# A change to a kernel

A Trainium2 kernel in Tile for eight cores. Each change is traced through the code before it is run; then its result is given, and at the end why.

## The inputs

From the reference program:

~~~python
D_MODEL = 1024
BATCH = 1
SEQ = 512
DEPTH = 1
MIX_WIDTH = D_MODEL
CONV_WIDTH = MIX_WIDTH // 2
CONV_GROUPS = 8
CONV_K = 3
HGRN_WIDTH = MIX_WIDTH - CONV_WIDTH
HGRN_HEAD_DIM = 128
HGRN_HEADS = HGRN_WIDTH // HGRN_HEAD_DIM
CHUNK = 64
IN_COLS = 3 * CONV_WIDTH + 4 * HGRN_WIDTH
N_MEM = 256
MEM_HEADS = 4
MEM_HEAD_DIM = D_MODEL // MEM_HEADS
PEER_HEADS = 8
PEER_N_KEYS = 128
PEER_N_EXPERTS = PEER_N_KEYS * PEER_N_KEYS
PEER_DK = 128
PEER_TOPK = 16
PEER_BLOCK = 128
EPS = 1e-6
kernel_name = "hymba_conv_hgrn2_memxattn_peer"
_drawn_inputs = setup_float32
def setup_float32(seed: int = 0) -> dict:
    key = jax.random.key(0)
    ks = jax.random.split(key, 24)
    f32 = jnp.float32
    L, D = DEPTH, D_MODEL
    def nrm(k, shape, scale):
        return jax.random.normal(k, shape, f32) * scale
    def gain(k, shape):
        return 1.0 + 0.02 * jax.random.normal(k, shape, f32)
    return {
        "x": jax.random.normal(ks[0], (BATCH, SEQ, D), f32),
        "mem": jax.random.normal(ks[1], (BATCH, N_MEM, D), f32),
        "mix_norm_w": gain(ks[2], (L, D)),
        "w_in": nrm(ks[3], (L, D, IN_COLS), D ** -0.5),
        "conv_w": nrm(ks[4], (L, CONV_K, CONV_WIDTH), CONV_K ** -0.5),
        "conv_norm_w": gain(ks[5], (L, CONV_WIDTH)),
        "hgrn_lb_logits": 0.1 * jax.random.normal(ks[6], (L + 1, HGRN_WIDTH), f32),
        "hgrn_norm_w": gain(ks[7], (L, HGRN_WIDTH)),
        "w_out": nrm(ks[8], (L, MIX_WIDTH, D), MIX_WIDTH ** -0.5),
        "xattn_norm_w": gain(ks[9], (L, D)),
        "mem_norm_w": gain(ks[10], (L, D)),
        "wq_mem": nrm(ks[11], (L, D, D), D ** -0.5),
        "wkv_mem": nrm(ks[12], (L, D, 2 * D), D ** -0.5),
        "wo_mem": nrm(ks[13], (L, D, D), D ** -0.5),
        "ffn_norm_w": gain(ks[14], (L, D)),
        "peer_w_query": nrm(ks[15], (L, D, PEER_HEADS * 2 * PEER_DK), D ** -0.5),
        "peer_sub_keys": nrm(ks[16], (L, PEER_HEADS, 2, PEER_N_KEYS, PEER_DK), PEER_DK ** -0.5),
        "peer_down": nrm(ks[17], (L, PEER_N_EXPERTS, D), D ** -0.5),
        "peer_up": nrm(ks[18], (L, PEER_N_EXPERTS, D), 0.5),
        "final_norm_w": gain(ks[19], (D,)),
    }
def setup_float32(seed=0):
    import zlib
    import numpy as np
    out = dict(_drawn_inputs(seed))
    spreads = {}
    factors = {'hgrn_lb_logits': 4.178,
     'hgrn_norm_w': 3.102,
     'xattn_norm_w': 6.272,
     'mem_norm_w': 5.1,
     'final_norm_w': 8.062,
     'ffn_norm_w': 7.712}
    for name, (base, spread) in spreads.items():
        noise = np.random.default_rng([zlib.crc32(name.encode()), seed]).standard_normal(out[name].shape)
        drawn = base * np.exp(spread * noise) if base else spread * noise
        out[name] = __import__('jax').numpy.asarray(drawn.astype(out[name].dtype))
    for name, factor in factors.items():
        out[name] = (out[name] * factor).astype(out[name].dtype)
    return out
def setup_inputs():
    return {k: jnp.asarray(v).astype(jnp.bfloat16) for k, v in setup_float32(0).items()}
~~~

## The kernel

This version passes the check below. Parts that the changes do not touch are left out, as marked.

~~~python
from concourse import mybir
import concourse.bass as bass
from concourse.masks import make_identity
AF = mybir.ActivationFunctionType
ALU = mybir.AluOpType
AX = mybir.AxisListType
BF = mybir.dt.bfloat16
F32 = mybir.dt.float32
F32R = mybir.dt.float32r
F16 = mybir.dt.float16
I32 = mybir.dt.int32
ALL8 = ("core_a", "core_b", "hbm")
GROUPS = [list(range(8))]
EPS = 1e-6
SEGS = [(0, 1, 16), (1, 1, 8), (2, 2, 5), (4, 4, 3), (8, 8, 1)]
NC2 = sum(a * b for _, a, b in SEGS)
NRS = 2
def input_shard_spec():
    return {
        "hgrn_lb_logits": (None, ("core_a", "core_b")),
        "conv_w": (None, None, ALL8),
        "conv_norm_w": (None, ALL8),
        "hgrn_norm_w": (None, ALL8),
        "peer_w_query": (None, None, ALL8),
        "peer_sub_keys": (None, ALL8, None, None, None),
        "peer_down": (None, ALL8, None),
        "peer_up": (None, ALL8, None),
    }
def bx(ap, axis, n):
    sh = list(ap.shape)
    sh[axis] = n
    return ap.broadcast_to(sh)
def bc(ap, axis, n):
    return bx(ap.unsqueeze(axis), axis, n)
def kernel(tc, ins, outs):
# ... lines 36 to 40 left out
    hs = slice(64, 128)
    with tc.sbuf_pool(name="fix", bufs=1) as fix, tc.psum_pool(name="psp", bufs=8) as psp:
        def ps(name):
            return psp.tile([128, 512], F32, name=name, tag="ps")
        downT = fix.tile([128, 8, 2048], BF, name="downT")
        wqy = fix.tile([128, 8, 256], BF, name="wqy")
        keysT = fix.tile([128, 2, 128], BF, name="keysT")
        idf = fix.tile([128, 128], F32, name="idf")
        idb = fix.tile([128, 128], BF, name="idb")
        idh = fix.tile([128, 128], F16, name="idh")
        ones_b = fix.tile([128, 128], BF, name="ones_b")
        epst = fix.tile([128, 1], F32, name="epst")
        vecT = fix.tile([128, 38], F32, name="vecT")
        keys = fix.tile([128, 2, 128], BF, name="keys")
        x2 = fix.tile([128, 8, 64], F32, name="x2")
        xT = fix.tile([128, 8, 512], BF, name="xT", tag="xT")
        kv = fix.tile([128, 512], F16, name="kv")
        mr = fix.tile([128, 258], F32, name="mr")
        r2g = fix.tile([128, 8, 64], F16, name="r2g")
        ymv = fix.tile([128, 8, 64], F32, name="ymv")
        yms = fix.tile([16, 64], F32R, name="yms")
# ... lines 62 to 66 left out
        eps256 = fix.tile([128, 1], F32, name="eps256")
        nc.vector.memset(eps256[:], EPS / 256.0)
        def rsqrt_into(out, in_, scale, tmp):
            nc.scalar.activation(out=tmp, in_=in_, func=AF.Ln, scale=scale, bias=epst[0 : in_.shape[0], :] if in_.start_partition() == 0 else epst[64:128, :])
            nc.scalar.activation(out=out, in_=tmp, func=AF.Exp, scale=-0.5)
        def warm(n, src):
            t = ps("warm")
            for _ in range(n):
                nc.tensor.matmul(t[:], lhsT=ones_b[:], rhs=src, start=True, stop=True)
        wpool_cm = tc.sbuf_pool(name="wts", bufs=1)
        wpool = wpool_cm.__enter__()
        wout = wpool.tile([128, 8, 1024], BF, name="wout")
        wq = wpool.tile([128, 8, 1024], BF, name="wq")
        wo = wpool.tile([128, 8, 1024], BF, name="wo")
        kvg = wpool.tile([128, 8, 512], F16, name="kvg")
        xo = wpool.tile([128, 8, 64], BF, name="xo")
        ms = tc.manual_schedule(engines={mybir.EngineType.PE, mybir.EngineType.Activation, mybir.EngineType.DVE, mybir.EngineType.Pool})
        ms.__enter__()
        with tc.sbuf_pool(name="p1", bufs=1) as p1:
            for k in range(0, 8, 4):
                nc.sync.dma_start_transpose(out=xT[:, k : k + 4, :], in_=x[:, k * 128 : (k + 4) * 128])
            vmix = p1.tile([8, 128], BF, name="vmix")
            nc.scalar.dma_start(out=vmix[:], in_=ins["mix_norm_w"][0].rearrange("(k p) -> k p", p=128))
            win = p1.tile([128, 8, 576], BF, name="win")
            wv_ = w_in.rearrange("(k p) n -> p k n", p=128)
            def ld(dst, off, n, eng=nc.sync):
                eng.dma_start(out=win[:, :, dst : dst + n], in_=wv_[:, :, bass.ds(off, n)])
            ld(192, head_off + 2048, 128, nc.scalar)
            vec = p1.tile([6, 128], BF, name="vec")
# ... lines 96 to 105 left out
            vecb = p1.tile([24, 128], BF, name="vecb")
            for i, nm in enumerate(("xattn_norm_w", "mem_norm_w", "ffn_norm_w")):
                nc.sync.dma_start(out=vecb[8 * i : 8 * i + 8, :], in_=ins[nm][0].rearrange("(k p) -> k p", p=128))
            memT = p1.tile([128, 8, 256], BF, name="memT")
            nc.sync.dma_start_transpose(out=memT[:], in_=mem)
            wkvt = p1.tile([128, 8, 256], BF, name="wkvt")
            nc.sync.dma_start(out=wkvt[:], in_=wkv.rearrange("(k p) n -> p k n", p=128)[:, :, bass.ds(pid * 256, 256)])
            LR = downT[:, 0:2, :].rearrange("p a b -> p (a b)").bitcast(F16)
# ... lines 114 to 116 left out
            ysq = p1.tile([128, 512], BF, name="ysq")
# ... lines 118 to 121 left out
            smask = p1.tile([128, 8, 64], BF, name="smask")
            nc.gpsimd.memset(smask[:], 1.0)
            nc.gpsimd.memset(smask[:, :, 0:1], 0.0)
            cmask = p1.tile([128, 128], F32, name="cmask")
# ... lines 126 to 128 left out
            blk_b = p1.tile([128, 2], BF, name="blk_b")
# ... lines 130 to 132 left out
            eg = p1.tile([128, 512], F32, name="eg")
            nc.gpsimd.memset(eg[:], 0.0)
            vh = p1.tile([128, 4, 128], F32R, name="vh")
            nc.gpsimd.tensor_copy(vh[:].rearrange("p a b -> p (a b)"), eg[:])
            S = p1.tile([128, 8, 128], F32R, name="S")
            nc.gpsimd.tensor_copy(S[:, :, 0:64], eg[:].rearrange("p (a b) -> p a b", b=64))
            u = p1.tile([64, 514], F32R, name="u")
            nc.gpsimd.tensor_copy(u[:, 0:2], eg[0:64, 0:2])
            facm = p1.tile([16, 4, 128], F32, name="facm")
            facr = p1.tile([16, 4, 128], F32R, name="facr")
# ... lines 143 to 148 left out
            kvc = p1.tile([128, 8], F32, name="kvc")
            nc.gpsimd.memset(kvc[:, 0:4], 1.0)
            nc.gpsimd.memset(kvc[:, 4:8], 0.0)
            skv = p1.tile([128, 4], F32, name="skv")
            nc.gpsimd.tensor_copy(skv[:, 0:1], kvc[:, bass.ds(pid, 1)])
            nc.gpsimd.tensor_scalar(out=skv[:, 1:2], in0=skv[:, 0:1], scalar1=-1.0, scalar2=1.0, op0=ALU.mult, op1=ALU.add)
            warm(7, junk[:])
            vps = psp.tile([128, 1024], BF, name="vps", tag="ps")
            nc.tensor.transpose(vps[:, 0:8], vmix[:], idb[0:8, 0:8])
            nc.vector.tensor_copy(vecT[:, 0:8], vps[:, 0:8])
            warm(4, junk[:])
            wr = p1.tile([128, 8, 576], F16, name="wr")
            def fold(off, n):
                for k in range(8):
                    nc.vector.tensor_scalar_mul(wr[:, k, off : off + n], win[:, k, off : off + n], mixw[:, k : k + 1])
            def fold_pool(off, n):
                for k in range(0, 8, 4):
                    nc.gpsimd.tensor_tensor(out=wr[:, k : k + 4, off : off + n], in0=win[:, k : k + 4, off : off + n], in1=bc(mixw[:, k : k + 4], 2, n), op=ALU.mult)
            def proj_k(t, off, k):
                nc.tensor.matmul(t[:], lhsT=wr[:, k, off : off + 128], rhs=xT[:, k, :], start=(k == 0), stop=(k == 7))
            def proj(off, name):
                t = ps(name)
                for k in range(8):
                    proj_k(t, off, k)
                return t
            def t512(name, p=128, dt=F32):
                return p1.tile([p, 512], dt, name=name)
            sqs = [p1.tile([128, 512], BF, name="sqk", bufs=4) for k in range(4)]
            def sq(k):
                if k % 4 >= 2:
                    nc.vector.tensor_tensor(out=sqs[k][:], in0=xT[:, k, :], in1=xT[:, k, :], op=ALU.mult)
                else:
                    nc.scalar.activation(out=sqs[k][:], in_=xT[:, k, :], func=AF.Square)
# ... lines 182 to 189 left out
            G = t512("G")
# ... lines 191 to 196 left out
            ci = t512("ci")
            vg = t512("vg")
            bs = t512("bs", 64)
            eq = lnt
            HF = [slice(0, 256), slice(256, 512)]
# ... lines 202 to 205 left out
            sqs += [p1.tile([128, 512], BF, name="sqk", bufs=4) for k in range(4)]
# ... lines 207 to 211 left out
            vps2 = psp.tile([128, 1024], BF, name="vps2", tag="ps")
            nc.tensor.transpose(vps2[:, 0:6], vec[:], idb[0:6, 0:6])
            nc.vector.tensor_copy(vecT[:, 32:38], vps2[:, 0:6])
            lbt = p1.tile([128, 8], F32, name="lbt")
            nc.vector.tensor_max(lbt[:, 0:1], vecT[:, 32:33], vecT[:, 33:34])
            nc.vector.tensor_scalar(out=lbt[:, 1:3], in0=vecT[:, 32:34], scalar1=lbt[:, 0:1], scalar2=None, op0=ALU.subtract)
            nc.scalar.activation(out=lbt[:, 3:5], in_=lbt[:, 1:3], func=AF.Exp)
            for k in (6, 4, 7, 5):
                nc.tensor.matmul(r_ps[:], lhsT=ones_b[:], rhs=sqs[k][:], start=False, stop=(k == 5))
# ... lines 221 to 229 left out
            nc.vector.tensor_scalar_mul(nomlb, omlb, -1.0)
            for sl in HF:
                nc.scalar.activation(out=lnt[:, sl], in_=r_ps[:, sl], func=AF.Ln, scale=1.0 / 1024, bias=epst[:])
            for sl in HF:
                nc.scalar.activation(out=r_b[:, sl], in_=lnt[:, sl], func=AF.Exp, scale=-0.5)
            for sl in HF:
                nc.vector.tensor_mul(fh[:, sl], f_ps[:, sl], r_b[:, sl])
            fold(64, 128)
            q_ps = proj(64, "q_ps")
            dg = p1.tile([64, 3, 128], F32R, name="dg")
            for jj in range(3):
                nc.gpsimd.tensor_scalar(out=dg[:, jj, :], in0=idf[0:64, :], scalar1=vecT[0:64, 34 + jj : 35 + jj], scalar2=None, op0=ALU.mult)
            fold_pool(320, 128)
            fold_pool(448, 128)
            fold_pool(0, 64)
            cc_cm = tc.collective(replica_groups=GROUPS, shared_outs=[ymv[:], yms[:], kvg[:]], sems=3)
            cc = cc_cm.__enter__()
            ci_ps = proj(320, "ci_ps")
            smf = smask[:].rearrange("p a b -> p (a b)")
            for sl in HF:
                nc.scalar.activation(out=ef[:, sl], in_=fh[:, sl], func=AF.Exp, scale=-1.0)
            for sl in HF:
                nc.scalar.activation(out=fh[:, sl], in_=ef[:, sl], func=AF.Ln, bias=1.0)
            for sl in HF:
                nc.scalar.activation(out=ef[:, sl], in_=fh[:, sl], func=AF.Exp, scale=-1.0)
            for sl in HF:
                nc.scalar.activation(out=lf[:, sl], in_=ef[:, sl], func=AF.Ln, scale=omlb, bias=lb)
            for sl in HF:
                nc.vector.tensor_tensor_scan(out=G[:, sl], data0=smf[:, sl], data1=lf[:, sl], initial=0.0, op0=ALU.mult, op1=ALU.add)
            for sl in HF:
                nc.scalar.activation(out=emG[:, sl], in_=G[:, sl], func=AF.Exp, scale=-1.0)
                nc.scalar.activation(out=eG[:, sl], in_=G[:, sl], func=AF.Exp)
            vps3 = psp.tile([128, 1024], BF, name="vps3", tag="ps")
            nc.tensor.transpose(vps3[:, 0:24], vecb[:], idb[0:24, 0:24])
# ... lines 264 to 268 left out
            kteT = p1.tile([128, 4, 128], F32R, name="kteT")
            u_ps = [ps("u_ps0"), ps("u_ps1")]
            a_ps = ps("a_ps")
            AT = p1.tile([128, 4, 128], F32R, name="AT")
            def kk_half(h):
                sl = HF[h]
                nc.vector.tensor_scalar(out=kk[:, sl], in0=ef[:, sl], scalar1=nomlb, scalar2=omlb, op0=ALU.mult, op1=ALU.add)
            def qh_half(h):
                sl = HF[h]
                nc.vector.tensor_mul(qh[:, sl], q_ps[:, sl], r_b[:, sl])
                nc.scalar.activation(out=eq[:, sl], in_=qh[:, sl], func=AF.Exp, scale=-1.0)
            def kinv_half(h):
                sl = HF[h]
                nc.vector.tensor_mul(kinv[:, sl], kk[:, sl], emG[:, sl])
            def kte_half(h):
                sl = HF[h]
                nc.vector.tensor_tensor(
                    out=kte[:, sl].rearrange("p (n c) -> p n c", c=64), in0=kinv[:, sl].rearrange("p (n c) -> p n c", c=64),
                    in1=bx(eG3[:, 4 * h : 4 * h + 4, 63:64], 2, 64), op=ALU.mult)
            def kt_half(h):
                for p in (2 * h, 2 * h + 1):
                    nc.tensor.transpose(kt_ps[:, p * 128 : p * 128 + 128], kte[:, p * 128 : p * 128 + 128], idf[:])
                nc.scalar.copy(kteT[:, 2 * h : 2 * h + 2, :].rearrange("p a b -> p (a b)"), kt_ps[:, HF[h]])
            def umm(n):
                h, p = n % 2, n // 2
                nc.tensor.matmul(u_ps[h][:, p * 64 : p * 64 + 64], lhsT=kteT[64 * h : 64 * h + 64, p, :], rhs=vh[64 * h : 64 * h + 64, p, 64:128], start=True, stop=True)
            def qd_half(h):
                sl = HF[h]
                nc.vector.tensor_mul(qh[:, sl], qh[:, sl], eq[:, sl])
                nc.vector.tensor_mul(qd[:, sl], qh[:, sl], eG[:, sl])
            def a_half(h):
                for p in (2 * h, 2 * h + 1):
                    s2 = slice(p * 128, p * 128 + 128)
                    nc.tensor.matmul(a_ps[:, s2], lhsT=kinv[:, s2], rhs=qd[:, s2], start=True, stop=True)
            def at_half(h):
                nc.vector.tensor_tensor(out=AT[:, 2 * h : 2 * h + 2], in0=a_ps[:, HF[h]].rearrange("p (a b) -> p a b", a=2), in1=bc(cmask[:], 1, 2), op=ALU.mult)
            def s_step(n):
                nc.vector.scalar_tensor_tensor(out=S[:, n + 1, 64:128], in0=S[:, n, 64:128], scalar=eG[:, n * 64 + 63 : n * 64 + 64],
                                               in1=u_ps[n % 2][:, (n // 2) * 64 : (n // 2) * 64 + 64], op0=ALU.mult, op1=ALU.add)
            kk_half(0)
            qh_half(0)
            kinv_half(0)
            qh_half(1)
            kte_half(0)
            kk_half(1)
            kinv_half(1)
            nc.vector.tensor_mul(ci[:], ci_ps[:], r_b[:])
            kte_half(1)
            nc.vector.tensor_copy(wq[:, 0, 0:1], kte[:, 511:512])
            nc.sync.dma_start(out=wq[:, 0:4], in_=wq_v[:, 0:4])
            nc.sync.dma_start(out=wq[:, 4:5], in_=wq_v[:, 4:5])
            nc.vector.tensor_copy(vecT[:, 16:24], vps3[:, 8:16])
            nc.vector.tensor_scalar_mul(vecT[:, 8:16], vps3[:, 0:8], 0.0625)
            nc.vector.tensor_scalar_mul(vecT[:, 24:32], vps3[:, 16:24], 0.0625)
            for sl in HF:
                nc.scalar.activation(out=eq[:, sl], in_=eq[:, sl], func=AF.Ln, bias=1.0)
            for k in range(4):
                proj_k(vg_ps, 448, k)
            kt_half(0)
            for sl in HF:
                nc.scalar.activation(out=eq[:, sl], in_=eq[:, sl], func=AF.Exp, scale=-1.0)
            for k in range(4, 8):
                proj_k(vg_ps, 448, k)
# ... lines 332 to 347 left out
            for k in range(0, 8, 2):
                nc.gpsimd.tensor_copy(LR[:, bass.ds(off_w + k * 256, 512)], wkvt[:, k : k + 2].rearrange("p k n -> p (k n)"))
            def mh_mul(k):
                nc.gpsimd.tensor_tensor(out=LR[:, bass.ds(off_m + k * 256, 512)].rearrange("p (k n) -> p k n", n=256), in0=memT[:, k : k + 2], in1=bc(memw[:, k : k + 2], 2, 256), op=ALU.mult)
            msqs = [p1.tile([128, 2, 256], BF, name="msq", bufs=4) for k in range(0, 8, 2)]
            mr_ps = ps("mr_ps")
            def msq(j):
                nc.scalar.activation(out=msqs[j][:], in_=memT[:, 2 * j : 2 * j + 2], func=AF.Square)
            def mr_mm(k):
                q = msqs[k // 2]
                nc.tensor.matmul(mr_ps[:, 0:256], lhsT=ones_b[:], rhs=q[:, k % 2, :], start=(k == 0), stop=(k == 7), skip_group_check=True)
                for m in range(2):
                    nc.tensor.matmul(mr_ps[:, 256 + m : 257 + m], lhsT=q[:, k % 2, m * 128 : m * 128 + 128], rhs=ones_b[:, 0:1], start=False, stop=(k == 7), skip_group_check=True)
            mh_mul(0)
            msq(0)
            msq(1)
            nc.vector.tensor_mul(vg[:], vg_ps[:], r_b[:])
            nc.vector.tensor_copy(S[:, 1, 64:128], u_ps[0][:, 0:64])
            nc.gpsimd.tensor_tensor(out=u[:, 2:514], in0=ci[0:64, :], in1=vg[0:64, :], op=ALU.mult)
            mh_mul(2)
            mh_mul(4)
            s_step(1)
            s_step(2)
            at_half(0)
            s_step(3)
            at_half(1)
            s_step(4)
            nc.vector.tensor_mul(bs[:], b_ps[0:64, :], r_b[0:64, :])
            s_step(5)
            s_step(6)
            nc.scalar.activation(out=eg[hs, :], in_=vg[hs, :], func=AF.Exp, scale=-1.0)
            nc.scalar.activation(out=eg[hs, :], in_=eg[hs, :], func=AF.Ln, bias=1.0)
            nc.scalar.activation(out=eg[hs, :], in_=eg[hs, :], func=AF.Exp, scale=-1.0)
            msq(2)
            msq(3)
            nc.gpsimd.tensor_tensor(out=vg[hs, :], in0=vg[hs, :], in1=eg[hs, :], op=ALU.mult)
            mh_mul(6)
            nc.gpsimd.tensor_copy(xo[:], xT[:, :, bass.ds(pid * 64, 64)])
            o_ps = [ps("o_ps0"), ps("o_ps1")]
            def at_mm(p):
                nc.tensor.matmul(o_ps[p // 2][:, (p % 2) * 128 : (p % 2) * 128 + 128], lhsT=vh[:, p, :], rhs=AT[:, p, :], start=(p % 2 == 0), stop=False, skip_group_check=True)
            def s_mm(n):
                nc.tensor.matmul(o_ps[n // 4][:, (n % 4) * 64 : (n % 4) * 64 + 64], lhsT=S[:, n, :], rhs=qd[:, n * 64 : n * 64 + 64], start=False, stop=(n % 4 == 3), skip_group_check=True)
            at_mm(0)
            at_mm(1)
            for n in range(1, 4):
                s_mm(n)
            cv_ps = ps("cv_ps")
            for jj in range(3):
# ... lines 397 to 401 left out
            for k in range(4):
                mr_mm(k)
            kv_ps = [ps("kv_ps0"), ps("kv_ps1")]
            def kv_mm(c, k0, k1):
                for k in range(k0, k1):
                    nc.tensor.matmul(kv_ps[c][:, 0:256], lhsT=LR[:, k * 256 + c * 128 : k * 256 + c * 128 + 128], rhs=LR[:, 2048 + k * 256 : 2304 + k * 256], start=(k == 0), stop=(k == 7))
            yc = t512("yc", 64)
            nc.vector.tensor_mul(yc[:], cv_ps[0:64, :], bs[:])
            ymy = p1.tile([128, 8, 64], F32, name="ymy")
            ymq = p1.tile([2, 8, 64], F32R, name="ymq")
            y_ps = [ps("y_ps0"), ps("y_ps1")]
            for h in range(2):
                nc.scalar.activation(out=ysq[hs, HF[h]], in_=o_ps[h][hs, 0:256], func=AF.Square)
                nc.vector.tensor_tensor(out=ysq[0:64, HF[h]], in0=yc[:, HF[h]], in1=yc[:, HF[h]], op=ALU.mult)
                nc.tensor.matmul(y_ps[h][0:2, 0:256], lhsT=blk_b[:], rhs=ysq[:, HF[h]], start=True, stop=True)
            for k in range(4, 8):
                mr_mm(k)
            nc.scalar.copy(ymq[:, 0:4].rearrange("p r t -> p (r t)"), y_ps[0][0:2, 0:256])
            nc.vector.tensor_copy(ymq[:, 4:8].rearrange("p r t -> p (r t)"), y_ps[1][0:2, 0:256])
            nc.vector.tensor_copy(wq[0:2, 5, 0:1], ymq[:, 4, 0:1])
            nc.vector.tensor_copy(wo[0:2, 0, 0:1], ymq[:, 4, 0:1])
            for h in range(2):
                nc.vector.scalar_tensor_tensor(out=ymy[hs, 4 * h : 4 * h + 4].rearrange("p r t -> p (r t)"), in0=o_ps[h][hs, 0:256], scalar=vecT[hs, 37:38], in1=vg[hs, HF[h]], op0=ALU.mult, op1=ALU.mult)
            nc.scalar.activation(out=ymy[0:64], in_=yc[:].rearrange("p (r t) -> p r t", t=64), func=AF.Copy, scale=vecT[0:64, 37:38])
            nc.sync.dma_start(out=wq[:, 5:8], in_=wq_v[:, 5:8])
            wo_v = ins["wo_mem"][0].rearrange("(k p) n -> p k n", p=128)
            nc.sync.dma_start(out=wo[:, 0:2], in_=wo_v[:, 0:2])
            inc2 = cc.remote_dma_broadcast_einops(yms[:], ymq[:], remote_sem=cc.sems[2], rearrange="R p S f -> S (p R) f")
            inc0 = cc.remote_dma_broadcast_einops(ymv[:], ymy[:], remote_sem=cc.sems[0], rearrange="R p S f -> S p R f")
            cc.wait_inc(cc.sems[2], inc2, acquire=[yms[:]])
            mt = p1.tile([128, 258], F32, name="mt")
            rsqrt_into(mr[:], mr_ps[:, 0:258], 1.0 / 1024, mt[:])
            kvf = p1.tile([128, 2, 256], F32, name="kvf")
            nc.vector.tensor_scalar_mul(skv[:, 2:4], mr[:, 256:258], skv[:, 1:2])
            for c in range(2):
                nc.vector.tensor_scalar(out=kvf[:, c], in0=mr[:, 0:256], scalar1=skv[:, 0:1], scalar2=skv[:, 2 + c : 3 + c], op0=ALU.mult, op1=ALU.add)
            kv_mm(0, 0, 8)
            nc.vector.tensor_mul(kv[:, 0:256], kv_ps[0][:, 0:256], kvf[:, 0])
            kv_mm(1, 0, 4)
            fa_ps = ps("fa_ps")
            for h in range(4):
                nc.tensor.matmul(fa_ps[:, h * 64 : h * 64 + 64], lhsT=facr[:, h, :], rhs=yms[:], start=True, stop=True)
            kv_mm(1, 4, 8)
            nc.vector.tensor_mul(kv[:, 256:512], kv_ps[1][:, 0:256], kvf[:, 1])
            inc1 = cc.remote_dma_broadcast_einops(kvg[:], kv[:], remote_sem=cc.sems[1], repeat="R p f -> S p R f")
            warm(2, junk[:])
            cc.wait_inc(cc.sems[0], inc0, acquire=[ymv[:]])
        with tc.sbuf_pool(name="p2", bufs=1, reuse_waits="tile") as p2:
            fl = p2.tile([128, 4, 64], F32, name="fl")
            fac = p2.tile([128, 4, 64], F32, name="fac")
            nc.scalar.activation(out=fl[:], in_=fa_ps[:, 0:256].rearrange("p (h t) -> p h t", t=64), func=AF.Ln, bias=epst[:])
            nc.scalar.activation(out=fac[:], in_=fl[:], func=AF.Exp, scale=-0.5)
            def dense(w, act, nm, res, mid=None):
                banks = [ps(nm + "0"), ps(nm + "1")]
                for h in range(2):
                    for j, rt in enumerate(res):
                        nc.tensor.matmul(banks[h][:, 0:256], lhsT=idb[:], rhs=rt[:, 4 * h : 4 * h + 4, :].rearrange("p k t -> p (k t)"), start=(j == 0), stop=False, skip_group_check=True)
                for kh in range(2):
                    if kh == 1 and mid is not None:
                        mid()
                    for m in range(8):
                        for k in range(4):
                            nc.tensor.matmul(banks[m // 4][:, (m % 4) * 64 : (m % 4) * 64 + 64], lhsT=w[:, kh * 4 + k, m * 128 : m * 128 + 128], rhs=act[kh][:, k, :],
                                             start=(not res and kh == 0 and m % 4 == 0 and k == 0), stop=(kh == 1 and k == 3), skip_group_check=True)
                return banks
            def norm_mm(sqs2, t):
                for k in range(8):
                    nc.tensor.matmul(t[:, 0:64], lhsT=ones_b[:], rhs=sqs2[k // 4][:, k % 4, :], start=(k == 0), stop=(k == 7))
            def norm_act(t, nm, scale, eps):
                l = p2.tile([128, 64], F32, name=nm + "l")
                r = p2.tile([128, 64], F32, name=nm + "r")
                nc.scalar.activation(out=l[:], in_=t[:, 0:64], func=AF.Ln, scale=scale, bias=eps)
                nc.scalar.activation(out=r[:], in_=l[:], func=AF.Exp, scale=-0.5)
                return r
            def halves(name, dt):
                return [p2.tile([128, 4, 64], dt, name=f"{name}{h}") for h in range(2)]
            KH = [slice(0, 4), slice(4, 8)]
            v3 = lambda t: t[:, 0:256].rearrange("p (m t) -> p m t", t=64)
            yn = halves("yn", F16)
            for h in range(2):
                nc.vector.tensor_tensor(out=yn[h][:].rearrange("p (a e) t -> p a e t", e=2), in0=ymv[:, KH[h]].rearrange("p (a e) t -> p a e t", e=2),
                                        in1=bc(fac[:, 2 * h : 2 * h + 2], 2, 2), op=ALU.mult)
            cc.wait_inc(cc.sems[1], inc1, acquire=[kvg[:]])
            cc_cm.__exit__(None, None, None)
            h3u = fix.tile([128, 8, 8, 64], F16, name="h3u", tag="xT")
            cc_cm = tc.collective(replica_groups=GROUPS, shared_outs=[h3u[:], r2g[:]], sems=5)
            cc = cc_cm.__enter__()
            nc.vector.tensor_copy(wo[:, 2, 0:1], yn[1][:, 0, 0:1])
            nc.sync.dma_start(out=wo[:, 2:4], in_=wo_v[:, 2:4])
            o1 = dense(wout, yn, "o1_", [xo])
            xw = halves("xw", F16)
            n1s = halves("n1s", BF)
            for h in range(2):
                nc.vector.tensor_tensor(out=xw[h][:], in0=v3(o1[h]), in1=bc(xaw[:, KH[h]], 2, 64), op=ALU.mult)
                nc.scalar.activation(out=n1s[h][:], in_=v3(o1[h]), func=AF.Square)
            nc.vector.tensor_copy(wo[:, 4, 0:1], xw[1][:, 0, 0:1])
            nc.sync.dma_start(out=wo[:, 4:8], in_=wo_v[:, 4:8])
            n1p = ps("n1p")
            q1 = dense(wq, xw, "q1_", [], mid=lambda: norm_mm(n1s, n1p))
            r1 = norm_act(n1p, "n1", 1.0 / 1024, epst[:])
            x1 = p2.tile([128, 8, 64], F32, name="x1")
            x1h = p2.tile([128, 8, 64], BF, name="x1h")
            x1l = p2.tile([128, 8, 64], BF, name="x1l")
# ... lines 505 to 509 left out
            for h in range(2):
                nc.vector.tensor_tensor(out=qT[h][:], in0=v3(q1[h]), in1=bc(r1[:], 1, 4), op=ALU.mult)
            dn0 = p2.tile([128, 1, 1024], BF, name="dn0")
            nc.vector.tensor_copy(dn0[:, 0, 0:1], qT[1][:, 0, 0:1])
            nc.sync.dma_start(out=dn0[:], in_=ins["peer_down"][0][0:128, :].rearrange("(e p) d -> p e d", p=128))
            nc.vector.tensor_copy(keys[:, 0, 0:1], qT[1][:, 0, 0:1])
            nc.vector.tensor_copy(wqy[:, 0, 0:1], qT[1][:, 0, 0:1])
            nc.sync.dma_start(out=keys[:], in_=ins["peer_sub_keys"][0, 0].rearrange("p k d -> k p d"))
            nc.sync.dma_start(out=wqy[:], in_=ins["peer_w_query"][0].rearrange("(k p) n -> p k n", p=128))
            s_ps = [ps("s_ps0"), ps("s_ps1")]
            for hh in range(2):
                for c in range(2):
                    for half in range(2):
                        nc.tensor.matmul(s_ps[hh][64 * half : 64 * half + 64, 0:256], lhsT=qT[half][:, hh * 2 + c, :], rhs=kvg[:, half * 2 + hh, c * 256 : c * 256 + 256],
                                         start=(c == 0), stop=(c == 1), skip_group_check=True)
            warm(4, wout[:, 0, 0:512])
            mx = [p2.tile([128, 4], F32, name=f"mx{hh}") for hh in range(2)]
            prh = [p2.tile([128, 256], F16, name=f"prh{hh}") for hh in range(2)]
            dgr = [p2.tile([128, 128], F16, name=f"dgr{hh}") for hh in range(2)]
            pt_ps = [ps("pt0"), ps("pt1")]
            pT = [p2.tile([128, 2, 2, 64], F16, name=f"pT{hh}") for hh in range(2)]
            for hh in range(2):
                nc.vector.tensor_reduce(out=mx[hh][:, 0:1], in_=s_ps[hh][:, 0:256], axis=AX.X, op=ALU.max, negate=True)
                nc.scalar.activation(out=prh[hh][:], in_=s_ps[hh][:, 0:256], func=AF.Exp, bias=mx[hh][:, 0:1], accum_out=mx[hh][:, 1:2])
            a_o = [ps("a_o0"), ps("a_o1")]
            for hh in range(2):
# ... lines 536 to 539 left out
            for hh in range(2):
# ... lines 541 to 545 left out
                for half in range(2):
                    for c in range(2):
                        ch = half * 4 + hh * 2 + c
                        for mc2 in range(2):
                            nc.tensor.matmul(a_o[half][:, (ch % 4) * 64 : (ch % 4) * 64 + 64], lhsT=kvg[:, 4 + ch // 2, mc2 * 256 + c * 128 : mc2 * 256 + c * 128 + 128], rhs=pT[hh][:, mc2, half, :],
                                             start=(mc2 == 0), stop=(mc2 == 1))
            ao = halves("ao", F16)
            nc.vector.tensor_copy(ao[0][:], v3(a_o[0]))
            nc.scalar.copy(ao[1][:], v3(a_o[1]))
            KQ = [slice(2 * q, 2 * q + 2) for q in range(4)]
            o2 = dense(wo, ao, "o2_", [x1h, x1l])
            n2s = halves("n2s", BF)
            xw2 = p2.tile([128, 8, 64], F16, name="xw2")
            for h in range(2):
                for q in range(2):
                    nc.vector.tensor_tensor(out=xw2[:, KQ[2 * h + q]], in0=v3(o2[h])[:, KQ[q]], in1=bc(ffw[:, KQ[2 * h + q]], 2, 64), op=ALU.mult)
                nc.scalar.activation(out=n2s[h][:], in_=v3(o2[h]), func=AF.Square)
            n2p = ps("n2p")
            kp = psp.tile([128, 1024], BF, name="kp", tag="ps")
            for j in range(2):
                nc.tensor.transpose(kp[:, j * 128 : j * 128 + 128], keys[:, j, :], idb[:])
            dps = [psp.tile([128, 1024], BF, name=f"dp{e}", tag="ps") for e in range(1)]
            def dp_t(e):
                for k in range(8):
                    nc.tensor.transpose(dps[e][:, k * 128 : k * 128 + 128], dn0[:, e, k * 128 : k * 128 + 128], idb[:])
            def dp_c(e, copy):
                copy(downT[:, :, e * 128 : e * 128 + 128], dps[e][:].rearrange("p (k n) -> p k n", n=128))
            dp_t(0)
            norm_mm(n2s, n2p)
            r2l = p2.tile([128, 64], F32, name="r2l")
            r2 = p2.tile([128, 64], F16, name="r2")
            nc.scalar.activation(out=r2l[:], in_=n2p[:, 0:64], func=AF.Ln, scale=1.0 / (1024 * 256), bias=eps256[:])
            nc.scalar.activation(out=r2[:], in_=r2l[:], func=AF.Exp, scale=-0.5)
            for h in range(2):
                nc.scalar.copy(x2[:, KH[h]], v3(o2[h]))
            nc.vector.tensor_copy(keysT[:].rearrange("p a b -> p (a b)"), kp[:, 0:256])
            dp_c(0, nc.vector.tensor_copy)
            incs = [cc.remote_dma_broadcast_einops(h3u[:, :, KQ[q], :], xw2[:, KQ[q], :], remote_sem=cc.sems[q], repeat="R p k t -> S p R k t") for q in range(4)]
            incs.append(cc.remote_dma_broadcast_einops(r2g[:], r2[:], remote_sem=cc.sems[4], repeat="R p t -> S p R t"))
            for q in range(4):
                cc.wait_inc(cc.sems[q], incs[q], acquire=[h3u[:, :, KQ[q], :]])
            cc.wait_inc(cc.sems[4], incs[4], acquire=[r2g[:]])
            cc_cm.__exit__(None, None, None)
        wpool_cm.__exit__(None, None, None)
        dsrc = ins["peer_down"][0]
        for e0, en in ((128, 128), (256, 256), (512, 512), (1024, 512), (1536, 512)):
            nc.sync.dma_start_transpose(out=downT[:, :, e0 : e0 + en], in_=dsrc[e0 : e0 + en, :])
        with tc.sbuf_pool(name="p3", bufs=1, reuse_waits="tile") as p3:
            up = p3.tile([128, 16, 1024], BF, name="up")
            nc.vector.tensor_copy(up[:, 0, 0:1], h3u[:, 0, 0, 0:1])
            def load_up(a, b):
                nc.sync.dma_start(out=up[:, a:b, :], in_=ins["peer_up"][0][128 * a : 128 * b, :].rearrange("(k p) n -> p k n", p=128))
            load_up(0, 8)
            fnw = p3.tile([64, 256], BF, name="fnw")
            for c in range(4):
                nc.sync.dma_start(out=fnw[16 * c : 16 * c + 16, :], in_=ins["final_norm_w"][256 * c : 256 * c + 256].partition_broadcast(16))
            iota_k = p3.tile([128, 4, 128], I32, name="iota_k")
            nc.gpsimd.iota(iota_k[:], pattern=[[0, 4], [1, 128]], base=0, channel_multiplier=0)
            q3T = p3.tile([128, 2, 512], F16, name="q3T")
            q3p = [ps("q3_0"), ps("q3_1")]
            h3g = p3.tile([128, 8, 8, 64], F16, name="h3g")
# ... lines 607 to 610 left out
            for k in range(8):
                nc.vector.tensor_tensor(out=h3g[:, :, k, :], in0=h3u[:, :, k, :], in1=r2g[:], op=ALU.mult)
            for s in range(2):
                nc.vector.tensor_tensor(out=q3T[:, s, :], in0=q3p[s][:], in1=r2g[:].rearrange("p r t -> p (r t)"), op=ALU.mult)
            AT2 = p3.tile([128, 16, 512], BF, name="AT2")
            def down(i):
                t = ps("dn")
                for k in range(8):
                    nc.tensor.matmul(t[:], lhsT=downT[:, k, i * 128 : i * 128 + 128], rhs=h3g[:, :, k, :], start=(k == 0), stop=(k == 7))
                nc.scalar.activation(out=AT2[:, i, :], in_=t[:], func=AF.Gelu)
            down(0)
            enc = p3.tile([128, 8, 128], F32, name="enc")
            NEG = -3.0e38
            top = p3.tile([128, 8, 16], F32, name="top")
            tmp = p3.tile([128, 8, 128], F32, name="tmp", tag="tmp")
# ... lines 626 to 641 left out
            idx_i = p3.tile([128, 8, 16], I32, name="idx_i")
            idx = p3.tile([128, 8, 16], BF, name="idx")
            nc.vector.tensor_single_scalar(out=idx_i[:], in_=top[:].bitcast(I32), scalar=127, op=ALU.bitwise_and)
            nc.vector.tensor_copy(idx[:], idx_i[:])
            code = p3.tile([128, 4, NC2], I32, name="code")
            cand = p3.tile([128, 4, NC2], F32, name="cand")
            m16 = p3.tile([128, 16, 16], BF, name="m16")
# ... lines 649 to 659 left out
            best = p3.tile([128, 4, 16], F32, name="best")
            ctmp = p3.tile([128, 4, NC2], F32, name="ctmp")
# ... lines 662 to 667 left out
            LT = p3.tile([128, 3, 64], BF, name="LT")
            cc_cm = tc.collective(replica_groups=GROUPS, shared_outs=[LT[:]], sems=1)
            cc = cc_cm.__enter__()
            gex = p3.tile([128, 4, 16], F32, name="gex")
            gsm = p3.tile([128, 4], F32, name="gsm")
            nc.vector.tensor_tensor(out=gex[:], in0=best[:], in1=bx(best[:, :, 0:1], 2, 16), op=ALU.subtract)
            nc.scalar.activation(out=gex[:], in_=gex[:], func=AF.Exp)
            L = p3.tile([128, 3, 64], BF, name="L")
            L4 = L[:].rearrange("p x (h k) -> p x h k", k=16)
            idx4 = idx[:].rearrange("p (h s) k -> p h s k", s=2)
            for side in range(2):
                pi = p3.tile([128, 64], I32, name=f"pi{side}")
                pf = p3.tile([128, 4, 16], BF, name=f"pf{side}")
# ... lines 681 to 686 left out
                eqt = p3.tile([128, 4, 16, 16], BF, name=f"eqt{side}", tag="tmp")
# ... lines 688 to 696 left out
            iotaj = p3.tile([128, 128, 16], BF, name="iotaj")
            nc.gpsimd.iota(iotaj[:], pattern=[[1, 128], [0, 16]], base=0, channel_multiplier=0, allow_small_or_imprecise_dtypes=True)
            x2c = p3.tile([128, 4, 2, 4, 16], F32, name="x2c")
            for e in range(2):
                nc.gpsimd.tensor_copy(x2c[:, :, e], x2[:].rearrange("p (c e) (g t) -> p e g c t", e=2, t=16)[:, e])
            selc = p3.tile([128, 4, 4, 16], BF, name="selc")
            sel = p3.tile([128, 16], BF, name="sel")
# ... lines 704 to 707 left out
            selt = p3.tile([64, 16], F32, name="selt")
            nc.vector.tensor_reduce(out=selt[:], in_=idf[0:64, 0:64].rearrange("p (c t) -> p t c", c=4), axis=AX.X, op=ALU.max)
            selall = p3.tile([64, 4, 16], F32, name="selall")
            nc.gpsimd.tensor_copy(selall[:], bc(selt[:], 1, 4))
            Lm = p3.tile([16, 8, 3, 64], BF, name="Lm")
            lts = [psp.tile([128, 2, 512], BF, name=f"lt{b}", tag="ps") for b in range(2)]
# ... lines 714 to 723 left out
            inc = cc.remote_dma_broadcast_einops(LT[:].rearrange("p x t -> p (x t)"), Lm[:].rearrange("p s x t -> p s (x t)"), remote_sem=cc.sems[0], rearrange="R p S f -> S (R p) f")
            cc.wait_inc(cc.sems[0], inc, acquire=[LT[:]])
            cc_cm.__exit__(None, None, None)
            load_up(8, 16)
            for i in range(9, 12):
                down(i)
            with tc.sbuf_pool(name="p3r", bufs=2) as p3r:
                def build(g):
                    ts = slice(16 * g, 16 * g + 16)
                    Bo = p3r.tile([128, 128, 16], BF, name="Bo", tag="BW", bufs=3)
                    Ao = p3r.tile([128, 128, 16], BF, name="Ao")
# ... lines 735 to 737 left out
                    Gs = p3r.tile([128, 8, 16, 16], BF, name="Gs")
# ... lines 739 to 746 left out
                    Gr = p3r.tile([128, 8, 16, 16], BF, name="Gr", bufs=4)
                    with tc.collective(replica_groups=GROUPS, shared_outs=[Gr[:]], sems=1) as cc:
                        inc = cc.remote_dma_broadcast_einops(Gr[:].rearrange("p r i t -> p r (i t)"), Gs[:].rearrange("p r i t -> p r (i t)"), remote_sem=cc.sems[0], rearrange="R p S f -> S p R f")
                        cc.wait_inc(cc.sems[0], inc, acquire=[Gr[:]])
                    return Gr
                def weights(g, Gr, W, q):
                    ts = slice(16 * g, 16 * g + 16)
                    qs = slice(4 * q, 4 * q + 4)
                    av = AT2[:].rearrange("p i (r t) -> p i r t", r=8)[:, :, :, ts]
                    nc.vector.tensor_tensor(out=W[:, qs], in0=av[:, qs], in1=Gr[:].rearrange("p r i t -> p i r t")[:, qs], op=ALU.mult)
                def up_mm(W, d, mids={}, n=512):
                    t = ps("upp")
                    for i in range(16):
                        if i in mids:
                            mids[i]()
                        nc.tensor.matmul(t[:, 0:n], lhsT=W[:, i].rearrange("p r t -> p (r t)"), rhs=up[:, i, d * n : d * n + n], start=(i == 0), stop=(i == 15))
                    return t
                def pr_tile(n):
                    return p3r.tile([128, n], BF, name=f"pr{n}", bufs=3 if n == 512 else 2)
                def send(cc, i, pr_, po):
                    return i, pr_, cc.remote_dma_broadcast_einops(pr_[:], po[:], remote_sem=cc.sems[i], rearrange="R (S p) n -> S (R p) n")
                def reduce_to(rs, po):
                    with tc.collective(replica_groups=GROUPS, shared_outs=[rs], shared_ins=[po[:]], sems=1) as cc:
                        inc = cc.remote_dma_broadcast_einops(rs, po[:], remote_sem=cc.sems[0], reduce="R (S t) (c n) -> S (c t) n", op=ALU.add, sizes={"c": 2})
                        cc.wait_inc(cc.sems[0], inc, acquire=[rs], acquire_for_writing=[po[:]])
                def recv(cc, i, pr_, inc):
                    cc.wait_inc(cc.sems[i], inc, acquire=[pr_[:]])
                ov_ = outs[0][0].rearrange("(r g t) (c n) -> g (t c) r n", r=8, g=4, n=256)
                def finish_a(g, prs):
# ... lines 776 to 780 left out
                    if g < NRS:
                        x3 = p3r.tile([64, 256], F32, name="x3")
                        nc.vector.tensor_add(x3[:], fin[0:64, 0:256], prs[:])
                        fin = x3
                    scr = p3r.tile([64, 256], BF, name="scr")
                    st = p3r.tile([64, 4], F32, name="st")
                    nc.scalar.activation(out=scr[:], in_=fin[0:64, 0:256], func=AF.Square, accum_out=st[:, 0:1])
                    return fin, st
                def finish_b(cc, i, og, g, fin, st):
                    ssp = ps("ssp")
                    nc.tensor.matmul(ssp[0:64, 0:1], lhsT=selall[:].rearrange("p a b -> p (a b)"), rhs=st[:, 0:1], start=True, stop=True)
                    rsqrt_into(st[:, 2:3], ssp[0:64, 0:1], 1.0 / 1024, st[:, 1:2])
                    fo = p3r.tile([64, 256], BF, name="fo")
                    nc.vector.scalar_tensor_tensor(out=fo[:], in0=fin[0:64, 0:256], scalar=st[:, 2:3], in1=fnw[:], op0=ALU.mult, op1=ALU.mult)
                    inc = cc.remote_dma_broadcast_einops(og[:], fo[:], remote_sem=cc.sems[i], repeat="R (c t) f -> S (t c) R f", sizes={"c": 4})
                    cc.wait_inc(cc.sems[i], inc, acquire=[og[:]])
                    nc.sync.dma_start(out=ov_[g], in_=og[:])
                def new_w():
                    return p3r.tile([128, 16, 8, 16], BF, name="W", tag="BW", bufs=3)
# ... lines 800 to 806 left out
                W = new_w()
# ... lines 808 to 814 left out
                for g in range(4):
                    fa_ = []
                    if g < NRS:
                        rs = p3r.tile([64, 256], BF, name="rs")
                        po = [p3r.tile([128, 512], BF, name=f"po{d}", tag="po") for d in range(2)]
                        og = p3r.tile([64, 8, 256], BF, name="og") if g else None
                        def fin_b():
                            with tc.collective(replica_groups=GROUPS, shared_outs=[og[:]], sems=1) as cc:
                                finish_b(cc, 0, og, g - 1, *fa_[0])
# ... lines 824 to 832 left out
                        W = Wn
# ... lines 834 to 836 left out
                    ogs = [p3r.tile([64, 8, 256], BF, name="og") for _ in range((g > 0) + (g == 3))]
# ... lines 838 to 840 left out
                    po = [p3r.tile([128, 512], BF, name=f"po{d}", tag="po") for d in range(2 if g < 3 else 1)]
# ... lines 842 to 844 left out
                    if g < 3:
# ... lines 846 to 851 left out
                        W = Wn
                    else:
                        sent = []
                        for d in (2, 3):
                            t = up_mm(W, d, n=256)
                            poq = p3r.tile([128, 256], BF, name="poq")
# ... lines 858 to 866 left out
~~~

## The check

Each version is built for the chip and then run in the instruction-level simulator with its race detector on. The run must end, and the outputs must be finite and agree with the reference within bounds. A version can fail by a data race, a semaphore race, a deadlock, NaN or inf, wrong values, a read of memory that it has not written, or a refusal by the build. The simulator fills memory that was never written with NaN and refuses most reads of bytes that still belong to an earlier tile. Tile gives a tile its slot at its first write; tiles of one tag take their slots in the order in which the code first writes them, while other ready work may be reordered; a deadlock over slots is found when the kernel is built. The race detector takes semaphore waits and drains, with what follows from them, as order. Queue order serves between TensorE's matmuls and transposes, except in the row-tile case below; on another engine it does not order a compute instruction's write after an earlier compute instruction's read, whatever the distance. It also counts as data races, when nothing orders them, two engines on one PSUM bank and 32-partition quadrant, reads included; two matmuls from different row tiles of one tiling mode into one bank and quadrant; and two Pool instructions in which different Q7 cores both read or both write the same 16 partitions, the cores being counted from each operand's start partition. A wait on an engine's compute instruction covers its earlier compute instructions. Most reads of SBUF or PSUM bytes last written under another tensor's name are refused, padding included.

## Change 1, to the kernel above

~~~diff
--- before.py
+++ after.py
@@ -316,7 +316,7 @@
             kte_half(1)
             nc.vector.tensor_copy(wq[:, 0, 0:1], kte[:, 511:512])
             nc.sync.dma_start(out=wq[:, 0:4], in_=wq_v[:, 0:4])
-            nc.sync.dma_start(out=wq[:, 4:5], in_=wq_v[:, 4:5])
+            nc.sync.dma_start(out=wq[:, 4:6], in_=wq_v[:, 4:6])
             nc.vector.tensor_copy(vecT[:, 16:24], vps3[:, 8:16])
             nc.vector.tensor_scalar_mul(vecT[:, 8:16], vps3[:, 0:8], 0.0625)
             nc.vector.tensor_scalar_mul(vecT[:, 24:32], vps3[:, 16:24], 0.0625)
@@ -365,7 +365,6 @@
             nc.vector.tensor_copy(S[:, 1, 64:128], u_ps[0][:, 0:64])
             nc.gpsimd.tensor_tensor(out=u[:, 2:514], in0=ci[0:64, :], in1=vg[0:64, :], op=ALU.mult)
             mh_mul(2)
-            mh_mul(4)
             s_step(1)
             s_step(2)
             at_half(0)
@@ -381,6 +380,7 @@
             msq(2)
             msq(3)
             nc.gpsimd.tensor_tensor(out=vg[hs, :], in0=vg[hs, :], in1=eg[hs, :], op=ALU.mult)
+            mh_mul(4)
             mh_mul(6)
             nc.gpsimd.tensor_copy(xo[:], xT[:, :, bass.ds(pid * 64, 64)])
             o_ps = [ps("o_ps0"), ps("o_ps1")]
@@ -416,14 +416,16 @@
                 nc.tensor.matmul(y_ps[h][0:2, 0:256], lhsT=blk_b[:], rhs=ysq[:, HF[h]], start=True, stop=True)
             for k in range(4, 8):
                 mr_mm(k)
+            def ymy_half(h):
+                nc.vector.scalar_tensor_tensor(out=ymy[hs, 4 * h : 4 * h + 4].rearrange("p r t -> p (r t)"), in0=o_ps[h][hs, 0:256], scalar=vecT[hs, 37:38], in1=vg[hs, HF[h]], op0=ALU.mult, op1=ALU.mult)
+            ymy_half(0)
             nc.scalar.copy(ymq[:, 0:4].rearrange("p r t -> p (r t)"), y_ps[0][0:2, 0:256])
             nc.vector.tensor_copy(ymq[:, 4:8].rearrange("p r t -> p (r t)"), y_ps[1][0:2, 0:256])
-            nc.vector.tensor_copy(wq[0:2, 5, 0:1], ymq[:, 4, 0:1])
+            nc.vector.tensor_copy(wq[0:2, 6, 0:1], ymq[:, 4, 0:1])
             nc.vector.tensor_copy(wo[0:2, 0, 0:1], ymq[:, 4, 0:1])
-            for h in range(2):
-                nc.vector.scalar_tensor_tensor(out=ymy[hs, 4 * h : 4 * h + 4].rearrange("p r t -> p (r t)"), in0=o_ps[h][hs, 0:256], scalar=vecT[hs, 37:38], in1=vg[hs, HF[h]], op0=ALU.mult, op1=ALU.mult)
+            ymy_half(1)
             nc.scalar.activation(out=ymy[0:64], in_=yc[:].rearrange("p (r t) -> p r t", t=64), func=AF.Copy, scale=vecT[0:64, 37:38])
-            nc.sync.dma_start(out=wq[:, 5:8], in_=wq_v[:, 5:8])
+            nc.sync.dma_start(out=wq[:, 6:8], in_=wq_v[:, 6:8])
             wo_v = ins["wo_mem"][0].rearrange("(k p) n -> p k n", p=128)
             nc.sync.dma_start(out=wo[:, 0:2], in_=wo_v[:, 0:2])
             inc2 = cc.remote_dma_broadcast_einops(yms[:], ymq[:], remote_sem=cc.sems[2], rearrange="R p S f -> S (p R) f")
@@ -435,22 +437,21 @@
             nc.vector.tensor_scalar_mul(skv[:, 2:4], mr[:, 256:258], skv[:, 1:2])
             for c in range(2):
                 nc.vector.tensor_scalar(out=kvf[:, c], in0=mr[:, 0:256], scalar1=skv[:, 0:1], scalar2=skv[:, 2 + c : 3 + c], op0=ALU.mult, op1=ALU.add)
-            kv_mm(0, 0, 8)
-            nc.vector.tensor_mul(kv[:, 0:256], kv_ps[0][:, 0:256], kvf[:, 0])
-            kv_mm(1, 0, 4)
+            kv_mm(0, 0, 6)
             fa_ps = ps("fa_ps")
             for h in range(4):
                 nc.tensor.matmul(fa_ps[:, h * 64 : h * 64 + 64], lhsT=facr[:, h, :], rhs=yms[:], start=True, stop=True)
-            kv_mm(1, 4, 8)
-            nc.vector.tensor_mul(kv[:, 256:512], kv_ps[1][:, 0:256], kvf[:, 1])
-            inc1 = cc.remote_dma_broadcast_einops(kvg[:], kv[:], remote_sem=cc.sems[1], repeat="R p f -> S p R f")
-            warm(2, junk[:])
+            kv_mm(0, 6, 8)
+            nc.vector.tensor_mul(kv[:, 0:256], kv_ps[0][:, 0:256], kvf[:, 0])
+            kv_mm(1, 0, 8)
             cc.wait_inc(cc.sems[0], inc0, acquire=[ymv[:]])
         with tc.sbuf_pool(name="p2", bufs=1, reuse_waits="tile") as p2:
             fl = p2.tile([128, 4, 64], F32, name="fl")
             fac = p2.tile([128, 4, 64], F32, name="fac")
-            nc.scalar.activation(out=fl[:], in_=fa_ps[:, 0:256].rearrange("p (h t) -> p h t", t=64), func=AF.Ln, bias=epst[:])
-            nc.scalar.activation(out=fac[:], in_=fl[:], func=AF.Exp, scale=-0.5)
+            for h in range(2):
+                nc.scalar.activation(out=fl[:, 2 * h : 2 * h + 2], in_=fa_ps[:, 128 * h : 128 * h + 128].rearrange("p (h t) -> p h t", t=64), func=AF.Ln, bias=epst[:])
+            for h in range(2):
+                nc.scalar.activation(out=fac[:, 2 * h : 2 * h + 2], in_=fl[:, 2 * h : 2 * h + 2], func=AF.Exp, scale=-0.5)
             def dense(w, act, nm, res, mid=None):
                 banks = [ps(nm + "0"), ps(nm + "1")]
                 for h in range(2):
@@ -481,6 +482,9 @@
             for h in range(2):
                 nc.vector.tensor_tensor(out=yn[h][:].rearrange("p (a e) t -> p a e t", e=2), in0=ymv[:, KH[h]].rearrange("p (a e) t -> p a e t", e=2),
                                         in1=bc(fac[:, 2 * h : 2 * h + 2], 2, 2), op=ALU.mult)
+                if h == 0:
+                    nc.vector.tensor_mul(kv[:, 256:512], kv_ps[1][:, 0:256], kvf[:, 1])
+                    inc1 = cc.remote_dma_broadcast_einops(kvg[:], kv[:], remote_sem=cc.sems[1], repeat="R p f -> S p R f")
             cc.wait_inc(cc.sems[1], inc1, acquire=[kvg[:]])
             cc_cm.__exit__(None, None, None)
             h3u = fix.tile([128, 8, 8, 64], F16, name="h3u", tag="xT")
~~~

### Trace

1. Hunks in diff order.
   - Load of `wq[:, 4:5]` widened to `wq[:, 4:6]`. It touches `wq` slab 5 on the sync queue.
   - `mh_mul(4)` moved on Pool behind the `vg[hs]` multiply. It writes the `LR` window at `off_m + 1024`.
   - `ymy_half(h)` splits the old loop. Half 0 now precedes the `ymq` copies. It touches `ymy`, `o_ps`, `vg`, `vecT`.
   - The stub write moves from `wq[0:2, 5, 0:1]` to slab 6, and the last `wq` load becomes 6:8.
   - `kv_mm` calls are regrouped around the `fa_ps` matmuls, and `warm(2, junk[:])` is removed.
   - `fl` and `fac` are made in two halves.
   - The multiply into `kv[:, 256:512]` and the broadcast `inc1` move from the `p1` block into the `p2` block, between `yn[0]` and `yn[1]`. They touch `kv_ps[1]`, `kvf`, `kv`, `kvg`, `cc.sems[1]`.

2. Is `wq` still covered exactly once? The loads are 0:4, 4:6, 6:8, so all eight slabs come from `wq_v`. The stub at slab 6 precedes its load in code, and both name `wq`, so Tile orders the overwrite. Slab 5 no longer has a stub, and none is needed for data. Closed by `nc.sync.dma_start(out=wq[:, 6:8], in_=wq_v[:, 6:8])`.

3. Does the later `mh_mul(4)` leave `LR` unwritten for `kv_mm`? `mh_mul` runs with k = 0, 2, 4, 6. Each call writes 512 elements at `off_m + k*256`, so 4 writes 1024 to 1535 of its window. All four calls stand before the first `kv_mm` call. `memT` and `memw` are unchanged. The Pool neighbours are the `vg[hs]` multiply and `mh_mul(6)`, which write different bytes. The readers are matmuls, for which Tile makes waits.

4. `ymy_half(0)` reads `o_ps[0][hs, 0:256]`, `vg[hs, 0:256]` and `vecT[hs, 37:38]`. The Pool write of `vg[hs]` is earlier in code. ScalarE squares the same PSUM quadrants earlier; Tile serialises accesses of two engines to one bank, so no collision follows. ScalarE's neighbouring copy reads `y_ps[0]`, another tile and so another bank. The operation has one PSUM tensor input, within the Trainium skill's limit of one for VectorE in its PSUM page. `ymy` halves 0 and 1 together cover r = 0 to 7 before `inc0`.

5. PSUM groups. `kv_mm(0, 0, 6)` starts at k = 0, `kv_mm(0, 6, 8)` stops at k = 7; the four `fa_ps` matmuls between go to another bank, so they clear no bits of `kv_ps[0]`. `kv_mm(1, 0, 8)` is one unbroken group. Slots of tag `ps`: first writes are now `kv_ps[0]`, `fa_ps`, `kv_ps[1]`. `fa_ps` is released by the two `Ln` calls and `kv_ps[1]` by the moved multiply. The next takers are `o1_0` and `o1_1`, later in code; nothing the moved multiply waits on needs `o1`. No slot cycle shows.

6. Removed block: `warm(2, junk[:])` produced nothing read and held no wait. Its tile only rotated the tag.

7. Semaphores. Every core sends `inc2` and `inc0` before waiting for them. `inc1` is now issued after the `cc.sems[0]` wait, but `inc0` does not depend on `inc1` on any core. `cc.sems[1]` still receives only `inc1`, and its wait stands immediately after the loop, before `cc_cm.__exit__`. No cross-core cycle.

8. `fl`/`fac` halves: h = 0 covers heads 0:2 from columns 0:128, h = 1 heads 2:4 from 128:256. `yn[0]` reads `fac[:, 0:2]`, `yn[1]` reads `fac[:, 2:4]`. Each is written first.

9. The moved multiply: `nc.vector.tensor_mul(kv[:, 256:512], kv_ps[1][:, 0:256], kvf[:, 1])`. `kv` belongs to `fix` and `kv_ps[1]` to `psp`, both still open. Where does `kvf` live? `kvf = p1.tile([128, 2, 256], F32, name="kvf")`. The block `with tc.sbuf_pool(name="p1", bufs=1) as p1:` ends after the `cc.sems[0]` wait, and `with tc.sbuf_pool(name="p2", bufs=1, reuse_waits="tile") as p2:` then opens. The Python variable survives, but the tile's pool has been closed.

10. Do other printed lines read a `p1` tile inside `p2`? The printed `p2` lines use `fix`, `wpool` and PSUM tiles: `xo`, `wout` and `kvg` come from `wpool`, `ones_b` and `kv` from `fix`. Even the `warm` there takes `wout` where the earlier ones took `junk`. `kvf` is the only read crossing the boundary in the printed lines, and it is new.

11. Would the bytes be overwritten before the read? Tiles of `p2` written ahead of it are `fl` (1024 bytes), `fac` (1024) and `yn[0]` (512). `kvf` is first written very late in `p1`, behind `win` (9216 bytes per partition) and many others, so if `p2` starts where `p1` did, those 2560 bytes probably miss it. Physically the values would likely still be there, so NaN or another tile's data is less likely than a lifetime error.

12. The lifetime remains broken: Tile generates a release per tile, and the region is handed back when the pool closes. An access recorded after that close names a tile that holds no space, and `reuse_waits="tile"` governs later tiles' waits, not late reads of a dead tile. How the builder reacts is not settled by a printed line, but a refusal while building is the natural result; a simulator refusal for stale bytes is next.

13. Weighing: hunks on `wq`, `LR`, `ymy`, PSUM groups and semaphores close. The use of `kvf` after its pool has closed is on every schedule and is met during the build, ahead of anything in simulation. The forecast is a build refusal, with some chance that the late read is tolerated because its bytes survive.

Verdict before the run: the build refuses it (chance of passing: 23 in 100).

### Result

The version deadlocked.

~~~text
concourse.bass_interp.DeadlockException: Deadlock detected!
Core 0, ins I-561, BassTilePoolBoundary (release boundary of pool p1) from kernel.py::85 deadlocked waiting for instruction I-574, InstTensorTensor from kernel.py::486 to complete in instruction I-561
Core 0, ins I-561, BassTilePoolBoundary (release boundary of pool p1) from kernel.py::85 deadlocked waiting for instruction I-1840, BassTileRelease from test.py::541 to start in instruction I-561
Core 0, ins I-562, BassTilePoolBoundary (alloc boundary of pool p2) from kernel.py::448 deadlocked waiting for instruction I-561, BassTilePoolBoundary (release boundary of pool p1) from kernel.py::85 to start in instruction I-562
Core 0, ins I-567, InstActivation from kernel.py::452 deadlocked waiting for instruction I-562, BassTilePoolBoundary (alloc boundary of pool p2) from kernel.py::448 to complete in instruction I-567
Core 0, ins I-568, InstActivation from kernel.py::452 deadlocked waiting for instruction I-562, BassTilePoolBoundary (alloc boundary of pool p2) from kernel.py::448 to complete in instruction I-568
Core 0, ins I-568, InstActivation from kernel.py::452 deadlocked waiting for instruction I-567, InstActivation from kernel.py::452 to start in instruction I-568
Core 0, ins I-569, InstActivation from kernel.py::454 deadlocked waiting for instruction I-567, InstActivation from kernel.py::452 to complete in instruction I-569
Core 0, ins I-569, InstActivation from kernel.py::454 deadlocked waiting for instruction I-562, BassTilePoolBoundary (alloc boundary of pool p2) from kernel.py::448 to complete in instruction I-569
Core 0, ins I-569, InstActivation from kernel.py::454 deadlocked waiting for instruction I-568, I
~~~

## Trying a fix

Steps 9 and 12 found it: p1's release boundary I-561 waits for I-574, the multiply reading `kvf`. I-574 likely sits behind `yn[0]`, whose `fac` needs p2's boundary I-562, which waits for I-561. `kvf` needs a longer-lived pool; `wpool` closes before `p3`. The message is cut.

~~~diff
--- before.py
+++ after.py
@@ -81,4 +81,5 @@
         kvg = wpool.tile([128, 8, 512], F16, name="kvg")
         xo = wpool.tile([128, 8, 64], BF, name="xo")
+        kvf = wpool.tile([128, 2, 256], F32, name="kvf")
         ms = tc.manual_schedule(engines={mybir.EngineType.PE, mybir.EngineType.Activation, mybir.EngineType.DVE, mybir.EngineType.Pool})
         ms.__enter__()
@@ -434,5 +435,4 @@
             mt = p1.tile([128, 258], F32, name="mt")
             rsqrt_into(mr[:], mr_ps[:, 0:258], 1.0 / 1024, mt[:])
-            kvf = p1.tile([128, 2, 256], F32, name="kvf")
             nc.vector.tensor_scalar_mul(skv[:, 2:4], mr[:, 256:258], skv[:, 1:2])
             for c in range(2):
~~~

With `kvf` in `wpool`, the release of `p1` no longer depends on the moved multiply, so `p2` can open. The 2048 bytes per partition move from one open pool to another, leaving the total during `p1` unchanged; `p2` appears smaller than `p1`, and `p3` is untouched. The other operands, `kv` and `kv_ps[1]`, already outlive `p1`. A left-out line or a race hidden by the deadlock is the remaining risk. Chance of passing: 88 in 100.

The patched version passed the check.

The run confirms that `kvf`'s place in `p1`, once the multiply had moved past the end of that block, was the fault; the patched version was not run on a chip. The patch cures the deadlock and keeps the multiply behind `yn[0]`. It gives up 2048 bytes per partition, held until `wpool` closes; `fix` would hold them through `p3`. "Steps 9 and 12 found it" is too generous: step 9 found the operand, while step 12 expected a dead tile to be refused. No hunk was tested alone.

## Why change 1 failed

The rule that decides the case comes from the message: a pool's release boundary waits for the last users of its tiles, and the alloc boundary of the next pool on its bytes waits for that release, so a late read holds the old pool open. `tc.manual_schedule` lists DVE, which keeps the multiply behind `yn[0]`; the edge between those two is read from the code, since the message is cut before it. Before the change the multiply stood inside the `p1` block, ahead of the boundary, so no user of a `p1` tile waited for `p2`.

On a chip. The build stops while the instructions are being ordered, so no program exists and nothing reaches a chip.

The trace in hindsight. Step 9 found the right operand, and step 10 rightly called it the only printed crossing. Step 12 went wrong with "the region is handed back when the pool closes", followed by "a refusal while building is the natural result". It assumed that the end of the `with` frees the space, so that the late read names a dead tile. The release depends on all accessors, the late one included, and step 12 did not follow that wait through the printed order of `fl`, `fac`, `yn[0]` and the multiply.

Step 11's guess about surviving bytes was beside the point, since `p2` cannot open. Step 13's "some chance that the late read is tolerated because its bytes survive" was false for the same reason: surviving bytes cannot break the wait between the boundaries. Step 7's "No cross-core cycle" holds for semaphores but looked only there. Step 5's "nothing the moved multiply waits on needs `o1`" stands, yet it did not ask what precedes the multiply on its queue.

To carry over. When a change moves an instruction past the end of a pool's block, check that every tile it touches comes from a pool still open there. If one does not, follow the closing pool's release to that instruction and see whether, in a fixed engine order, it sits behind work that needs the next pool.
